# A change to a kernel

A Trainium2 kernel in raw Bass. Each change is traced through the code before it is run; then its result is given, and at the end why.

## The inputs

From the reference program:

~~~python
D_MODEL = 1024
BATCH = 1
SEQ = 256
DEPTH = 2
N_MIXERS = 2
N_A_LAYERS = (DEPTH + 1) // 2
N_B_LAYERS = DEPTH // 2
EPS = 1e-6
D_FF = ((8 * D_MODEL // 3 + 127) // 128) * 128
A_DK = 128
A_DV = 128
A_HEADS = D_MODEL // A_DK
A_CONV = 4
A_CHUNK = 64
B_HD = 64
B_HEADS = D_MODEL // B_HD
B_KV_HEADS = 4
B_WINDOW = 128
B_BLOCK = 128
DEPTH_2 = 1
HEAD_DIM = 64
ATTN_Q_HEADS = D_MODEL // (2 * HEAD_DIM)
ATTN_KV_HEADS = ATTN_Q_HEADS // 4
ATTN_GROUP = ATTN_Q_HEADS // ATTN_KV_HEADS
ATTN_WIDTH = ATTN_Q_HEADS * HEAD_DIM
KV_WIDTH = ATTN_KV_HEADS * HEAD_DIM
WINDOW = 128
BLOCK = 128
ROPE_THETA = 500000.0
ROT_DIM = HEAD_DIM // 4
RWKV_HEADS = D_MODEL // (2 * HEAD_DIM)
RWKV_WIDTH = RWKV_HEADS * HEAD_DIM
DECAY_RANK = 64
ICLR_RANK = 64
GATE_RANK = 128
N_BRANCH = 2
D_FF_2 = 4 * D_MODEL
PLE_DIM = 256
NORM_EPS = 1e-6
GN_EPS = 64e-5
O_Q = 0
O_K = O_Q + ATTN_WIDTH
O_V = O_K + KV_WIDTH
O_RWKV = O_V + KV_WIDTH
O_GATE = O_RWKV + RWKV_COLS
_drawn_inputs = setup_inputs
def setup_inputs(seed=0):
    out = dict(first_inputs(seed))
    for name, value in second_inputs(seed + 1).items():
        if name != "x":
            out[name + "_2"] = value
    return out
def setup_inputs(seed=0):
    import zlib
    import numpy as np
    out = dict(_drawn_inputs(seed))
    spreads = {}
    factors = {'ffn1_norm': 3.741,
     'ffn2_norm': 4.946,
     'a_out_norm': 4.998,
     'b_sinks': 8.577,
     'q_norm_2': 8.0,
     'k_norm_2': 8.0,
     'sink_2': 8.0,
     'w2_2': 4.435,
     'k_k_2': 4.038,
     'k_a_2': 3.266,
     'lnx_w_2': 3.857,
     'lnx_b_2': 8.0,
     'norm_ple_2': 26.328,
     'b_b_in': 6.519,
     'b_b_out': 6.877}
    for name, (base, spread) in spreads.items():
        noise = np.random.default_rng([zlib.crc32(name.encode()), seed]).standard_normal(out[name].shape)
        drawn = base * np.exp(spread * noise) if base else spread * noise
        out[name] = __import__('jax').numpy.asarray(drawn.astype(out[name].dtype))
    for name, factor in factors.items():
        out[name] = (out[name] * factor).astype(out[name].dtype)
    return out
~~~

## The kernel

This version passes the check below. Parts that the changes do not touch are left out, as marked.

~~~python
import numpy as np
import concourse.bass as bass
from concourse import mybir
F32 = mybir.dt.float32
F32R = mybir.dt.float32r
U32 = mybir.dt.uint32
ALU = mybir.AluOpType
ACT = mybir.ActivationFunctionType
AX = mybir.AxisListType
P = 128
T = 256
NB = T // P
D = 1024
KD = D // P
# ... lines 15 to 28 left out
CONST_PARTS = [
    ("ident", P), ("ones", P), ("ones_head", P), ("upto", P), ("rotate", P), ("cos", T), ("sin", T),
    ("strict_up", P), ("neg_low", P), ("band_prev", T), ("band_first", T), ("band_last", T), ("tiny", 4),
]
MASK_PARTS = [("mask_fwd", 4 * P), ("mask_bwd", 4 * P), ("merge", LEVELS * P), ("merge_t", LEVELS * P)]
def _places(parts):
    where, cols = {}, 0
    for name, n in parts:
        where[name] = (cols, cols + n)
        cols += n
    return where, cols
CONST_AT, CONST_COLS = _places(CONST_PARTS)
MASK_AT, MASK_COLS = _places(MASK_PARTS)
def constants():
# ... lines 43 to 45 left out
    c["ident"] = p == f
# ... lines 47 to 59 left out
        for half in (0, 8):
# ... lines 61 to 63 left out
    up, upi, lo, loi = p < f, p <= f, p > f, p >= f
    c["strict_up"] = up
    c["mask_fwd"] = np.concatenate([up, upi, up, upi], 1)
    c["mask_bwd"] = np.concatenate([up, loi, lo, loi], 1)
# ... lines 68 to 97 left out
N_ROWS_A, N_ROWS_B = _rows()
JOBS = [("gu0", "narrow", 11), ("down0", "wide", 11), ("a_in", "narrow", 8), ("a_out", "wide", 4),
        ("gu1", "narrow", 11), ("down1", "wide", 11), ("gu2", "narrow", 11), ("down2", "wide", 11),
        ("b_in", "narrow", 3), ("b_out", "wide", 4), ("gu3", "narrow", 11), ("down3", "wide", 11),
        ("in2", "narrow", 9), ("up_attn", "wide", 2), ("up_rwkv", "wide", 2), ("out2", "wide", 4),
        ("ff1", "narrow", 8), ("ff2", "wide", 16), ("ple", "wide", 1), ("ple_gate", "wide", 4)]
PIECE_OF, FILL_OF, COUNT_OF = {}, {}, {}
_p = _f = 0
for _name, _kind, _n in JOBS:
    PIECE_OF[_name], FILL_OF[_name], COUNT_OF[_name] = _p, _f, _n
# ... lines 108 to 114 stand in the diff
    def take(self, name, shape, dt=F32):
        n = 1
        for x in shape[1:]:
            n *= x
        n *= 1 if dt == mybir.dt.uint8 else 4
        t = self.nc.alloc_sbuf_tensor_at(name, list(shape), dt, offset=self.at)
        self.at += -(-n // 32) * 32
        assert self.at <= self.end, (name, self.at, self.end)
        return t
class Chain:
    def __init__(self, eng, sem):
        self.eng, self.sem, self.n, self.turn = eng, sem, 0, 0
# ... lines 127 to 130 left out
def repeat(eng, n, body, chain=None, links=0):
    if n == 0:
        return
    if n == 1:
        body(0)
        return
    start = chain.n if chain else 0
    with eng.Fori(0, n) as i:
        if chain:
            chain.turn = i * links
        body(i)
    if chain:
        assert chain.n - start == links, (chain.n - start, links)
        chain.turn, chain.n = 0, start + links * n
def build(nc, A, out, stop=None):
# ... lines 146 to 150 left out
    xT = fixed.take("xT", [P, KD, T])
    cst = fixed.take("cst", [P, CONST_COLS])
    msk = fixed.take("msk", [P, MASK_COLS], mybir.dt.uint8)
    cols = fixed.take("cols", [P, 2 * P])
    bcast = fixed.take("bcast", [P, 40])
    p_hi = fixed.take("p_hi", [P, 2, T], F32R)
    p_lo = fixed.take("p_lo", [P, 2, T], F32R)
# ... lines 158 to 162 left out
    full3 = fixed.take("full3", [P, 3, 2, T])
    h_at = fixed.at
    h_hi = fixed.take("h_hi", [P, KD, T], F32R)
    h_lo = fixed.take("h_lo", [P, KD, T], F32R)
    arena = fixed.at
    end = 229344
    m = Map(nc, arena, end)
    g_hi = m.take("g_hi", [P, NF, T], F32R)
    g_lo = m.take("g_lo", [P, NF, T], F32R)
    act2 = m.take("act2", [P, 2, 2, T])
    full2 = m.take("full2", [P, 2, 2, T])
    m = Map(nc, arena, end)
    rows = m.take("rows", [P, 2, P])
    x_tok = m.take("x_tok", [P, NB, D])
    p_tok = m.take("p_tok", [P, NB, 2 * P])
    mask_f32 = m.take("mask_f32", [P, MASK_COLS])
    m = Map(nc, arena, end)
    y_tok = m.take("y_tok", [P, NB, D])
    def constant(name):
        a, b = CONST_AT[name]
        return cst[:, a:b]
    def mask8(name):
        a, b = MASK_AT[name]
        return msk[:, a:b]
    def column(name, i=0):
        if name in ROWS_A:
            return cols[:, ROWS_A[name][0] + i:ROWS_A[name][0] + i + 1]
        return cols[:, P + ROWS_B[name][0] + i:P + ROWS_B[name][0] + i + 1]
    ident = constant("ident")
# ... lines 192 to 195 left out
    D_ps = nc.alloc_psum_tensor("dense_ps", [P, 4, 512], F32)
    M_ps = nc.alloc_psum_tensor("mixer_ps", [P, 4, 512], F32)
    sems = {}
    def sem(name):
        if name not in sems:
            sems[name] = nc.alloc_semaphore(name)
        return sems[name]
    def alone(eng):
        eng.nop().then_inc(sem("passed"), 1)
# ... lines 205 to 207 left out
    piece_used = sem("piece_used")
    half_filled = sem("half_filled")
    dense_drained = sem("dense_drained")
    sq_ready = sem("sq_ready")
    sq_folded = sem("sq_folded")
    sq_summed = sem("sq_summed")
    gate_scaled = sem("gate_scaled")
    ss_ready = sem("ss_ready")
    rstd_ready = sem("rstd_ready")
# ... lines 217 to 223 stand in the diff
    gated = {"gu0": ("ffn1_w_gu", 0), "gu1": ("ffn2_w_gu", 0), "gu2": ("ffn1_w_gu", 1), "gu3": ("ffn2_w_gu", 1)}
    downs = {"down0": ("ffn1_w_down", 0), "down1": ("ffn2_w_down", 0), "down2": ("ffn1_w_down", 1),
             "down3": ("ffn2_w_down", 1)}
    others = {"a_in": "a_w_in", "a_out": "a_w_out", "b_in": "b_w_in", "b_out": "b_w_out", "in2": "w_in_2",
              "up_attn": "w_up_attn_2", "up_rwkv": "w_up_rwkv_2", "out2": "w_out_2", "ff1": "w_ff1_2",
              "ff2": "w_ff2_2", "ple": "w_ple_2", "ple_gate": "w_ple_gate_2"}
    STAGES = ["start", "ffn0", "mixer_a", "ffn1", "ffn2", "mixer_b", "ffn3", "final_norm", "hybrid",
              "ffn4", "ple", "finish"]
    if stop:
        STAGES = STAGES[:STAGES.index(stop) + 1] + ["finish"]
    jobs_of = {"ffn0": ["gu0", "down0"], "mixer_a": ["a_in", "a_out"], "ffn1": ["gu1", "down1"],
               "ffn2": ["gu2", "down2"], "mixer_b": ["b_in", "b_out"], "ffn3": ["gu3", "down3"],
               "hybrid": ["in2", "up_attn", "up_rwkv", "out2"], "ffn4": ["ff1", "ff2"],
# ... lines 237 to 239 left out
    pieces_of = {n: 2 * c if k == "narrow" else c for n, k, c in JOBS}
    n_pieces = PIECE_OF[jobs[-1]] + pieces_of[jobs[-1]] if jobs else 0
    NORM = {"ffn0": 0, "mixer_a": 1, "ffn1": 2, "ffn2": 3, "mixer_b": 4, "ffn3": 5, "final_norm": 6,
            "hybrid": 7, "ffn4": 8, "ple": 9}
    NORM_COL = {"ffn0": ("ffn1_norm", 0), "mixer_a": ("mix_norm", 0), "ffn1": ("ffn2_norm", 0),
# ... lines 245 to 247 left out
    BEFORE = {"mixer_a": "down0", "ffn1": "a_out", "ffn2": "down1", "mixer_b": "down2", "ffn3": "b_out",
# ... lines 249 to 251 left out
    for j in ("gu0", "gu1", "gu2", "gu3", "ff1"):
        chunk_of[j] = n_chunks
        n_chunks += COUNT_OF[j]
    LATE_SCALE = [s for s in STAGES if s in ("ffn0", "ffn1", "ffn2", "mixer_b", "ffn3", "hybrid", "ffn4")]
    stage_of = {j: s for s, js in jobs_of.items() for j in js}
    wide_jobs = [n for n, k, _ in JOBS if k == "wide"]
    x_ready = sem("x_ready")
    x_final = sem("x_final")
    def x_ready_at(stage):
        return 1 if stage == "ffn0" else 2
# ... lines 262 to 265 left out
    def wait_half(eng, job, e):
        if e == 0:
            eng.wait_ge(half_filled, wide_jobs.index(job) + 1)
        else:
            eng.wait_ge(piece_used, PIECE_OF[job] + pieces_of[job])
# ... lines 271 to 340 left out
    def inverse_pe(pe, nt_of, x, xt, y, ready, batch, last):
        for lv in range(LEVELS):
# ... lines 343 to 354 left out
            for half in range(2):
                pe.wait_ge(y_kept, 12 * batch + 2 * (lv - 1) + half + 1)
                pe.wait_ge(inv_up, 14 * batch + 2 * (lv - 1) + half + 1)
                for s_ in range(4 * half, 4 * half + 4):
# ... lines 359 to 361 left out
                    if lv < LEVELS - 1 or s_ % 4 in range(*last[1]):
                        end_ = pe.matmul(D_ps[:, half, o_], y[:, s_, :], xt[:, s_, :], start=True, stop=True)
# ... lines 364 to 369 left out
    def inverse_dve(dve, nt4_of, x, xt, batch, last):
        for lv in range(LEVELS):
            for half in range(2):
# ... lines 373 to 377 left out
                for i, (out_, name) in enumerate(((x, "merge"), (xt, "merge_t"))):
# ... lines 379 to 383 left out
                    else:
                        data = (banks(half, 1, D_ps) if i else banks(2 + half, 1))[:, a:b, :]
# ... lines 386 to 390 left out
    def mixer_a_pe(pe, run_narrow, wide):
# ... lines 392 to 399 left out
        for b in range(NB):
            last = pe.transpose(M_ps[:, 1, 16 * b:16 * b + 16], ba_fm[:, P * b:P * b + P], ident[0:16, 0:16])
# ... lines 402 to 405 left out
        pe.wait_ge(dense_drained, 2 + FILL_OF["a_in"] + COUNT_OF["a_in"])
        def group(g):
# ... lines 408 to 415 left out
            for h in range(HG):
                for b in range(NB):
                    pe.transpose(banks(0, 2)[:, 2 * h + b, :], kn[:, h, P * b:P * b + P], ident)
                    last = pe.transpose(banks(2, 2)[:, 2 * h + b, :], v_now[:, h, P * b:P * b + P], ident)
# ... lines 420 to 427 left out
            for h in range(HG):
                for b in range(NB):
                    kb = kn[:, h, P * b:P * b + P]
                    pe.matmul(banks(2, 2)[:, 2 * h + b, :], kb, kb, start=True, stop=True)
                    last = pe.matmul(banks(0, 2, D_ps)[:, 2 * h + b, :], kb, qn[:, h, P * b:P * b + P],
# ... lines 433 to 469 left out
    def mixer_a_act(act, link, narrow, splits):
        f0 = FILL_OF["a_in"]
        def conv(c, q):
# ... lines 473 to 477 left out
            for i in range(4):
                ps = D_ps[:, 2 * ((f0 + q) % 2) + i // 2, T * (i % 2):T * (i % 2) + T]
                w = cols[:, bass.ds(P + ROWS_B["a_w_conv"][0] + 72 + i + 4 * c, 1)]
# ... lines 481 to 535 left out
    def mixer_a_pool(pool):
        def group(g):
# ... lines 538 to 540 left out
            pool.tensor_copy(inv_t[:, :, :], over_mid(ident, 8)).then_inc(a_init, 1)
# ... lines 542 to 550 left out
    def mixer_a_dve(dve, link, narrow, splits, split_act):
# ... lines 552 to 554 left out
        split_act(ba_raw[:, :, :], ba_hi[:, :, 0:16], ba_lo[:, :, 0:16]).then_inc(ba_ready, 1)
        def conv(c, q):
# ... lines 557 to 565 left out
            last.then_inc(dense_drained, 1)
            dve.wait_ge(dense_drained, 2 + f0 + c + 1)
            dve.nop().then_inc(a_conv, 1)
        narrow("a_in", conv, 2, 0, 6)
        def z(c, q):
            dve.wait_ge(a_z, c + 1)
            zc = z_gate[:, 4 * c:4 * c + 4, :]
            dve.tensor_scalar(zc, zc, column("a_out_norm"), None, ALU.mult).then_inc(dense_drained, 1)
# ... lines 574 to 590 left out
        dve.nop().then_inc(a_gate[5], 1)
        dve.nop().then_inc(a_free, 1)
# ... lines 593 to 642 left out
        for half in range(2):
            k4 = slice(4 * half, 4 * half + 4)
            split_act(qkv[:, 16 + 4 * half:20 + 4 * half, :], o_hi[:, k4, :], o_lo[:, k4, :]).then_inc(a_osplit, 2)
# ... lines 646 to 699 left out
    def att_dve(dve, link, groups, small_, buf, sink, o_hi_, o_lo_, split_act, base):
# ... lines 701 to 716 left out
        for n, g in enumerate(groups):
# ... lines 718 to 728 left out
            split_act(o_, o_hi_[:, k2, t_], o_lo_[:, k2, t_]).then_inc(att_out, 1)
# ... lines 730 to 757 left out
    def mixer_b_dve(dve, link, narrow, splits, split_act, before_norm, by_rms):
        f0 = FILL_OF["b_in"]
        def body(c, q):
            ps = D_ps[:, 2 * ((f0 + q) % 2):2 * ((f0 + q) % 2) + 2, :].rearrange("p a (k t) -> p (a k) t", t=T)
            dve.tensor_tensor(qkv_b[:, 4 * c:4 * c + 4, :], ps, by_rms(4), ALU.mult).then_inc(dense_drained, 1)
            dve.wait_ge(dense_drained, 2 + f0 + c + 1)
            for i in range(4):
                last = dve.tensor_scalar(qkv_b[:, 4 * c + i, :], qkv_b[:, 4 * c + i, :], column("b_b_in", 4 * c + i),
                                         None, ALU.add)
            last.then_inc(b_qkv, 1)
        narrow("b_in", body)
        dve.wait_ge(att_vturned, 1)
        dve.tensor_copy(v_tok_b[:, :, :, :], D_ps[:, 3, :].rearrange("p (u b i) -> p u b i", u=2, b=2)).then_inc(att_vtok, 1)
# ... lines 771 to 774 left out
        for e in range(2):
# ... lines 776 to 780 left out
            last.then_inc(dense_drained, 1)
# ... lines 782 to 861 left out
    def load_lora(act):
        act.wait_ge(x_ready, 2)
        act.dma_start(lora[0:64, :, :], A["w2_2"][0].rearrange("d r c -> r d c")).then_inc(lora_loaded, 16)
        act.dma_start(lora[64:128, :, :], A["a2_2"][0].rearrange("d r c -> r d c")).then_inc(lora_loaded, 16)
        act.dma_start(g2w[:, :], A["g2_2"][0]).then_inc(lora_loaded, 16)
    def hybrid_pe(pe, run_narrow, wide):
        run_narrow("in2")
        pe.wait_ge(dense_drained, 2 + FILL_OF["in2"] + COUNT_OF["in2"])
# ... lines 870 to 987 left out
    def hybrid_pool(pool):
        pool.wait_ge(x_ready, 2)
# ... lines 990 to 992 left out
        pool.wait_ge(dense_drained, 2 + FILL_OF["in2"] + 5)
        pool.tensor_tensor(zs[:, :, :], zp[:, :, 0:T], zp[:, :, 2:T + 2], ALU.add).then_inc(c_sum, 1)
        pool.wait_ge(piece_used, PIECE_OF["in2"] + 2 * COUNT_OF["in2"])
        pool.memset(gram[:, :, :], 0.0).then_inc(c_edge, 1)
        def tile(i):
# ... lines 998 to 1000 left out
            pool.tensor_copy(xt_r[:, :, :], over_mid(ident, 8)).then_inc(r_init, 1)
        repeat(pool, 4, tile)
    def hybrid_act(act, link, narrow, splits):
# ... lines 1004 to 1007 left out
        def gates_(c, q):
            act.wait_ge(dense_drained, 2 + f0 + 5 + c + 1)
# ... lines 1010 to 1072 left out
    def hybrid_dve(dve, link, narrow, splits, split_act, by_rms):
        f0 = FILL_OF["in2"]
        def keep(c, q):
            ps = D_ps[:, 2 * ((f0 + q) % 2):2 * ((f0 + q) % 2) + 2, :].rearrange("p a (k t) -> p (a k) t", t=T)
            if c == 0:
                dve.tensor_tensor(qk[:, 0:4, :], ps, by_rms(4), ALU.mult).then_inc(dense_drained, 1)
            elif c == 1:
                dve.tensor_tensor(qk[:, 4, :], ps[:, 0, :], rstd[:, :], ALU.mult)
                dve.tensor_tensor(v_c[:, 0, :], ps[:, 1, :], rstd[:, :], ALU.mult)
                dve.tensor_tensor(zp[:, 0:2, 1:T + 1], ps[:, 2:4, :], by_rms(2), ALU.mult).then_inc(dense_drained, 1)
            else:
                dve.tensor_tensor(zp[:, 4 * c - 6:4 * c - 2, 1:T + 1], ps, by_rms(4),
                                  ALU.mult).then_inc(dense_drained, 1)
# ... lines 1086 to 1088 left out
        def gates_(c):
            ps = D_ps[:, 2 * ((f0 + 5 + c) % 2):2 * ((f0 + 5 + c) % 2) + 2, :].rearrange("p a (k t) -> p (a k) t", t=T)
            dve.tensor_tensor(gts[:, 4 * c:4 * c + 4, :], ps, by_rms(4), ALU.mult).then_inc(dense_drained, 1)
# ... lines 1092 to 1102 left out
        for c in range(4):
            narrow("in2", lambda _c, q: gates_(c), 0, 5 + c, 1)
# ... lines 1105 to 1111 left out
        for i, (a, b) in enumerate([(0, 2), (2, 4), (4, 5)]):
# ... lines 1113 to 1118 left out
        att_dve(dve, link, groups_c, small_c, buf_c, lambda g: bcast[:, g["sink"]:g["sink"] + 4], ao_hi_c, ao_lo_c,
                split_act, len(groups_b))
# ... lines 1121 to 1123 left out
        dve.nop().then_inc(r_free, 1)
        def tile(i):
            def z(k):
                return zs[:, bass.ds(4 * k + i, 1), :].rearrange("p a t -> p (a t)")
            def col(name, k=0):
                at = ROWS_A[name][0] if name in ROWS_A else P + ROWS_B[name][0]
                return cols[:, bass.ds(at + 4 * k + i, 1)]
# ... lines 1131 to 1142 left out
            for d in range(2):
                for b in range(NB):
# ... lines 1145 to 1218 left out
        for k in range(2):
            k2 = slice(2 * k, 2 * k + 2)
            split_act(zs[:, k2, :], rw_hi[:, k2, :], rw_lo[:, k2, :]).then_inc(r_split, 1)
        dve.wait_ge(r_split, 2)
        splits(2)
        for job, which in (("up_attn", 0), ("up_rwkv", 1)):
            f0 = FILL_OF[job]
            dst = merged if which == 0 else branch
            for e in range(2):
                wait_half(dve, job, e)
                ps = D_ps[:, 2 * ((f0 + e) % 2):2 * ((f0 + e) % 2) + 2, :].rearrange("p a (k t) -> p (a k) t", t=T)
                k4 = slice(4 * e, 4 * e + 4)
                dve.tensor_tensor(dst[:, k4, :], ps, gts[:, 8 * which + 4 * e:8 * which + 4 * e + 4, :],
                                  ALU.mult).then_inc(dense_drained, 1)
            splits(2 if which == 0 else 0)
        dve.wait_ge(dense_drained, 2 + FILL_OF["up_rwkv"] + 2)
        for k in range(4):
            k2 = slice(2 * k, 2 * k + 2)
            link(dve.tensor_tensor(merged[:, k2, :], merged[:, k2, :], branch[:, k2, :], ALU.add))
            split_act(merged[:, k2, :], mg_hi[:, k2, :], mg_lo[:, k2, :]).then_inc(m_ready, 1)
        splits(3)
    def ple_act(act, link, splits):
        splits(5)
        f0 = FILL_OF["ple_gate"]
        for e in range(2):
            wait_half(act, "ple_gate", e)
            ps = D_ps[:, 2 * ((f0 + e) % 2):2 * ((f0 + e) % 2) + 2, :].rearrange("p a (k t) -> p (a k) t", t=T)
            act.activation(ple_gate[:, 4 * e:4 * e + 4, :], ps, ACT.Sigmoid).then_inc(p_gate, 1)
    def ple_dve(dve, link, splits, norm):
        f0 = FILL_OF["ple"]
        for e in range(2):
            wait_half(dve, "ple", e)
            ps = D_ps[:, 2 * ((f0 + e) % 2):2 * ((f0 + e) % 2) + 2, :].rearrange("p a (k t) -> p (a k) t", t=T)
            dve.tensor_copy(ple_out[:, 4 * e:4 * e + 4, :], ps).then_inc(dense_drained, 1)
        norm("ple")
        splits(4)
        for e in range(2):
# ... lines 1256 to 1258 left out
            dve.tensor_tensor(xT[:, k4, :], xT[:, k4, :], ple_gate[:, k4, :], ALU.add).then_inc(x_final, 1)
    with nc.Block() as block:
        @block.sync
        def _(sp):
            def load_piece(p, src0, src1, turn=0):
                slot = p % RAW_SLOTS
                if p >= RAW_SLOTS:
                    sp.wait_ge(lo_ready, p - RAW_SLOTS + 1 + RAW_SLOTS * turn)
# ... lines 1267 to 1276 left out
                sp.dma_start(d0, src0).then_inc(raw_loaded[slot], 16)
                sp.dma_start(d1, src1).then_inc(raw_loaded[slot], 16)
            def load_gated(job):
                name, layer = gated[job]
                w = A[name][layer].rearrange("(k p) (s n) -> p k s n", p=P, s=2)
                p0 = PIECE_OF[job]
                def chunk(c, j, turn):
                    for r in range(2):
                        cols_ = w[:, 4 * r:4 * r + 4, :, bass.ds(c * 2 * P, 2 * P)]
                        load_piece(p0 + 2 * j + r, cols_[:, :, 0, :], cols_[:, :, 1, :], turn)
                first = 1 if p0 == 0 else 0
                if first:
                    chunk(0, 0, 0)
                    chunk(1, 1, 0)
                    sp.dma_start(mask_f32[:, :], A["masks"]).then_inc(mask_loaded, 16)
# ... lines 1292 to 1296 left out
                repeat(sp, whole, turn)
                for c in range(2 * (whole + first), n):
                    chunk(c, c, 0)
            def load_narrow(job):
                w = A[others[job]][0].rearrange("(k p) n -> p k n", p=P)
                p0, n = PIECE_OF[job], COUNT_OF[job]
                def chunk(c, j, turn):
                    for r in range(2):
                        cols_ = w[:, 4 * r:4 * r + 4, bass.ds(c * 512, 512)]
                        load_piece(p0 + 2 * j + r, cols_[:, 0:2, :], cols_[:, 2:4, :], turn)
# ... lines 1307 to 1309 left out
                repeat(sp, n // 2, turn)
                for c in range(n // 2 * 2, n):
                    chunk(c, c, 0)
            def load_wide(job):
                name, layer = downs.get(job) or (others[job], 0)
                w = A[name][layer].rearrange("(k p) n -> k p n", p=P)
                p0, n = PIECE_OF[job], COUNT_OF[job]
                def turn(t):
                    for r in range(4):
                        k = 2 * r + 8 * t
                        load_piece(p0 + r, w[bass.ds(k, 1)].rearrange("a p n -> (a p) n"),
                                   w[bass.ds(k + 1, 1)].rearrange("a p n -> (a p) n"), t)
                repeat(sp, n // 4, turn)
                for r in range(n // 4 * 4, n):
                    load_piece(p0 + r, w[2 * r], w[2 * r + 1])
            def load_rows():
# ... lines 1326 to 1330 left out
                for name in list(ROWS_A) + list(ROWS_B):
                    which, at, n = rows_of(name)
                    if name == "b_b_in":
                        v = A[name][0, 0:1024].rearrange("(c s t d) -> c s t d", c=2, s=2, t=4)
                        for c in range(2):
                            for s in range(2):
                                sp.dma_start(rows[at + 4 * c:at + 4 * c + 4, which, 64 * s:64 * s + 64],
                                             v[c, s]).then_inc(in_loaded, 16)
                                count += 1
                        sp.dma_start(rows[at + 8:at + 12, which, :],
                                     A[name][0, 1024:1536].rearrange("(r e) -> r e", e=P)).then_inc(in_loaded, 16)
                        count += 1
                        continue
                    if name in ("q_norm_2", "k_norm_2"):
                        for s in range(2):
                            sp.dma_start(rows[at:at + 1, which, 64 * s:64 * s + 64], A[name]).then_inc(in_loaded, 16)
                            count += 1
                        continue
                    ap = A[name]
                    names = "abcd"[:len(ap.shape)]
                    flat = ap if len(ap.shape) == 1 else ap.rearrange(
                        " ".join(names) + " -> (" + " ".join(names) + ")")
# ... lines 1353 to 1364 stand in the diff
                at += n
            with nc.allow_non_contiguous_dma(reason="the last 16 columns of w_in"):
                sp.dma_start(ba_raw[:, :, :],
                             A["a_w_in"][0, :, 4096:4112].rearrange("(k p) n -> p k n", p=P)).then_inc(in_loaded, 16)
            for s in STAGES:
                for j in jobs_of.get(s, []):
                    {"gu": load_gated}.get(j[:2], load_wide if kind_of[j] == "wide" else load_narrow)(j)
            sp.wait_ge(out_kept, NB)
            for b in range(NB):
                sp.dma_start(out[0, b * P:(b + 1) * P, :], y_tok[:, b, :]).then_inc(out_stored, 16)
            sp.wait_ge(out_stored, 16 * NB)
        @block.tensor
        def _(pe):
# ... lines 1378 to 1381 left out
            def narrow(job):
                p0, f0 = PIECE_OF[job], FILL_OF[job]
                h0 = h_before(stage_of[job])
                def chunk(j, turn, first=False):
                    pair = (f0 + j) % 2
                    pe.wait_ge(dense_drained, f0 + j + 1 + 2 * turn)
                    for r in range(2):
                        p = p0 + 2 * j + r
                        pe.wait_ge(lo_ready, p + 1 + 4 * turn)
                        for k in range(4):
                            kt = 4 * r + k
                            if first and kt % 2 == 0:
                                pe.wait_ge(h_ready, h0 + kt // 2 + 1)
                            for nt in range(4):
                                def part(w):
                                    return w[:, p % 2, 512 * k + P * nt:512 * k + P * nt + P]
                                o = D_ps[:, 2 * pair + nt // 2, T * (nt % 2):T * (nt % 2) + T]
                                last = three(o, part(w_hi), part(w_lo), h_hi[:, kt, :], h_lo[:, kt, :],
                                             start=kt == 0 and nt % 2 == 0, stop=kt == KD - 1 and nt % 2 == 1)
                        if r == 0:
                            last.then_inc(piece_used, 1)
                            if first and stage_of[job] in LATE_SCALE:
                                norm(stage_of[job])
                    last.then_inc(piece_used, 1)
                return chunk
            def run_narrow(job):
                n = COUNT_OF[job]
                chunk = narrow(job)
# ... lines 1410 to 1418 left out
            def wide(job, mh, ml, ready=None):
                p0, f0, n = PIECE_OF[job], FILL_OF[job], COUNT_OF[job]
                pe.wait_ge(dense_drained, f0 + 2)
                for r in range(n):
                    p = p0 + r
# ... lines 1424 to 1430 left out
                    for k, nt in order:
                        kt = 2 * r + k
                        pair = (f0 + nt // 4) % 2
                        o = D_ps[:, 2 * pair + nt % 4 // 2, T * (nt % 2):T * (nt % 2) + T]
# ... lines 1435 to 1437 left out
                                     start=kt == 0 and nt % 2 == 0, stop=kt == 2 * n - 1 and nt % 2 == 1)
                        if final and k == 1 and nt == 3:
                            last.then_inc(half_filled, 1)
                    last.then_inc(piece_used, 1)
            def norm(stage):
# ... lines 1443 to 1459 stand in the diff
                    norm(s)
                if s in ("ffn0", "ffn1", "ffn2", "ffn3", "ffn4"):
                    up, down = jobs_of[s]
                    run_narrow(up)
                    wide(down, g_hi, g_lo, (g_ready, chunk_of[up]))
                elif s == "mixer_a":
                    mixer_a_pe(pe, run_narrow, wide)
                elif s == "mixer_b":
                    mixer_b_pe(pe, run_narrow, wide)
                elif s == "hybrid":
                    hybrid_pe(pe, run_narrow, wide)
                elif s == "ple":
                    wide("ple", p_hi, p_lo)
                    norm(s)
                    wide("ple_gate", h_hi, h_lo, (h_ready, h_before("ple")))
            pe.wait_ge(x_final, 2)
            for b in range(NB):
                for k in range(KD):
                    last = pe.transpose(M_ps[:, (k // 4) + 2 * b, P * (k % 4):P * (k % 4) + P],
                                        xT[:, k, P * b:P * b + P], ident)
                last.then_inc(out_turned, 1)
        @block.gpsimd
        def _(pool):
            pool.wait_ge(const_loaded, 16)
            pool.wait_ge(mask_loaded, 16)
            pool.tensor_copy(msk[:, :], mask_f32[:, :]).then_inc(mask_kept, 1)
            for s in STAGES[1:-1]:
                n = NORM[s]
                for half in range(2):
                    pool.wait_ge(sq_ready, 2 * n + half + 1)
                    k = 4 * half
                    pool.tensor_tensor(sq[:, k:k + 2, :], sq[:, k:k + 2, :], sq[:, k + 2:k + 4, :],
                                       ALU.add).then_inc(sq_folded, 1)
                    pool.wait_ge(sq_folded, 5 * n + 2 * half + 1)
                    pool.tensor_tensor(sq[:, k, :], sq[:, k, :], sq[:, k + 1, :], ALU.add).then_inc(sq_folded, 1)
                pool.wait_ge(sq_folded, 5 * n + 4)
                pool.tensor_tensor(sq[:, 0, :], sq[:, 0, :], sq[:, 4, :], ALU.add).then_inc(sq_summed, 1)
                pool.wait_ge(sq_summed, n + 1)
                pool.nop().then_inc(sq_folded, 1)
                if s == "mixer_a":
                    mixer_a_pool(pool)
                elif s == "hybrid":
                    hybrid_pool(pool)
        @block.scalar
        def _(act):
            link = Chain(act, sem("act_chain"))
            ahead = [0]
            def split_hi(turn=0, q=0):
# ... lines 1508 to 1511 left out
                if p >= SPLIT_SLOTS:
                    act.wait_ge(piece_used, p - SPLIT_SLOTS + 1 + 4 * turn)
                if p in HEAD_PIECES:
                    assert isinstance(turn, int)
# ... lines 1516 to 1520 left out
            def splits(n):
                n = min(n, n_pieces - ahead[0])
                def turn(t):
                    for q in range(4):
                        split_hi(t, q)
                repeat(act, n // 4, turn)
                ahead[0] += n // 4 * 4
                for _ in range(n % 4):
                    split_hi()
                    ahead[0] += 1
            def narrow(job, body, links=0, first=0, n=None):
                n, p0 = n or COUNT_OF[job], PIECE_OF[job] + 2 * first
                def turn(t):
                    for q in range(2):
                        split_hi(t, 2 * q)
                        split_hi(t, 2 * q + 1)
                        act.wait_ge(piece_used, p0 + 2 * q + 2 + 4 * t)
                        body(2 * t + q, q)
                repeat(act, n // 2, turn, link, links)
# ... lines 1540 to 1549 stand in the diff
                for half in range(2):
                    if fill is None:
                        act.wait_ge(x_ready, x_ready_at(stage))
                    else:
                        act.wait_ge(dense_drained, 2 + fill + half + 1)
                    act.activation(sq[:, 4 * half:4 * half + 4, :], xT[:, 4 * half:4 * half + 4, :],
                                   ACT.Square).then_inc(sq_ready, 1)
                    if half == 0 and stage in BEFORE:
                        splits(1)
# ... lines 1559 to 1562 left out
            act.wait_ge(const_loaded, 16)
            splits(2)
            for s in STAGES[1:-1]:
                norm(s)
                if s in ("ffn0", "ffn1", "ffn2", "ffn3", "ffn4"):
                    up, down = jobs_of[s]
                    f0 = FILL_OF[up]
                    def body(c, q):
                        act.wait_ge(gate_scaled, chunk_of[up] + c + 1)
                        act.activation(act2[:, q, :, :], act2[:, q, :, :], ACT.Silu).then_inc(act_ready, 1)
                    def body_relu(c, q):
                        act.wait_ge(dense_drained, 2 + f0 + c)
                        for b in range(2):
                            act.activation(act2[:, b, :, :],
# ... lines 1577 to 1583 stand in the diff
                elif s == "mixer_b":
                    mixer_b_act(act, link, narrow, splits)
                elif s == "hybrid":
                    hybrid_act(act, link, narrow, splits)
                elif s == "ple":
                    ple_act(act, link, splits)
            for b in range(NB):
# ... lines 1591 to 1594 left out
        def _(dve):
# ... lines 1596 to 1610 left out
            def splits(n):
                n = min(n, n_pieces - ahead[0])
                def turn(t):
                    for q in range(4):
                        split_lo(t, q)
                repeat(dve, n // 4, turn)
                ahead[0] += n // 4 * 4
                for _ in range(n % 4):
                    split_lo()
                    ahead[0] += 1
            def narrow(job, body, links=0, first=0, n=None):
                n, p0 = n or COUNT_OF[job], PIECE_OF[job] + 2 * first
                def turn(t):
                    for q in range(2):
                        split_lo(t, 2 * q)
                        split_lo(t, 2 * q + 1)
                        dve.wait_ge(piece_used, p0 + 2 * q + 2 + 4 * t)
                        body(2 * t + q, q)
                repeat(dve, n // 2, turn, link, 2 * links)
# ... lines 1630 to 1639 stand in the diff
            def times_w(stage, halves=(0, 1)):
                name, c0 = NORM_COL[stage]
                for j in [2 * e + i for e in halves for i in range(2)]:
                    for k in (2 * j, 2 * j + 1):
                        last = dve.tensor_scalar(full3[:, j % 3, k % 2, :], xT[:, k, :], column(name, c0 + k), None,
                                                 ALU.mult)
                    link(last)
                    split_act(full3[:, j % 3, :, :], h_hi[:, 2 * j:2 * j + 2, :],
                              h_lo[:, 2 * j:2 * j + 2, :]).then_inc(h_ready, 1)
            def norm(stage, to_h=True):
# ... lines 1650 to 1652 left out
                if stage in LATE_SCALE:
                    return
                if not to_h:
                    for k in range(KD):
                        last = dve.scalar_tensor_tensor(out=xT[:, k, :], in0=xT[:, k, :], scalar=column(name, c0 + k),
                                                        in1=rstd[:, :], op0=ALU.mult, op1=ALU.mult)
                    last.then_inc(x_ready, 1)
                    dve.wait_ge(x_ready, x_ready_at("hybrid"))
                    return
                for j in range(6):
                    last = None
                    if j >= 2:
                        i = j - 2
                        dve.tensor_tensor(h_lo[:, 2 * i:2 * i + 2, :], full3[:, i % 3, :, :],
                                          h_hi[:, 2 * i:2 * i + 2, :].bitcast(F32),
                                          ALU.subtract).then_inc(h_ready, 1)
                    if j < 4:
                        for k in (2 * j, 2 * j + 1):
                            last = dve.scalar_tensor_tensor(out=full3[:, j % 3, k % 2, :], in0=xT[:, k, :],
                                                            scalar=column(name, c0 + k), in1=rstd[:, :],
                                                            op0=ALU.mult, op1=ALU.mult)
                    if 1 <= j < 5:
                        i = j - 1
                        last = dve.tensor_copy(h_hi[:, 2 * i:2 * i + 2, :], full3[:, i % 3, :, :])
                    if last is not None:
                        link(last)
            def before_norm(stage, e):
                dve.wait_ge(dense_drained, 2 + fill_before(stage) + e + 1)
                times_w(stage, (e,))
            def next_stage(s):
                return STAGES[STAGES.index(s) + 1]
            def residual(job, scale):
                f0 = FILL_OF[job]
                for e in range(2):
                    pair = 2 * ((f0 + e) % 2)
                    wait_half(dve, job, e)
                    x2 = xT[:, 4 * e:4 * e + 4, :].rearrange("p k t -> p (k t)")
                    dve.scalar_tensor_tensor(out=x2, in0=D_ps[:, pair:pair + 2, :].rearrange("p a n -> p (a n)"),
                                             scalar=scale, in1=x2, op0=ALU.mult, op1=ALU.add).then_inc(dense_drained, 1)
                    if next_stage(stage_of[job]) in LATE_SCALE:
                        before_norm(next_stage(stage_of[job]), e)
# ... lines 1694 to 1712 stand in the diff
                if s != "ple":
                    norm(s, s != "final_norm")
                if s == "ffn0":
                    dve.wait_ge(mask_kept, 1)
                if s in ("ffn0", "ffn1", "ffn2", "ffn3", "ffn4"):
                    up, down = jobs_of[s]
                    f0, c0 = FILL_OF[up], chunk_of[up]
                    def body(c, q):
                        lower, upper = (D_ps[:, 2 * ((f0 + q) % 2) + i, :].rearrange("p (k t) -> p k t", t=T)
                                        for i in range(2))
                        dve.tensor_tensor(act2[:, q, :, :], lower, by_rms(2), ALU.mult).then_inc(gate_scaled, 1)
                        dve.tensor_tensor(full2[:, q, :, :], upper, by_rms(2), ALU.mult).then_inc(dense_drained, 1)
                        dve.wait_ge(dense_drained, 2 + f0 + c + 1)
                        dve.wait_ge(act_ready, chunk_of[up] + c + 1)
                        link(dve.tensor_tensor(full2[:, q, :, :], act2[:, q, :, :], full2[:, q, :, :], ALU.mult))
                        k = bass.ds(2 * c, 2)
                        split_act(full2[:, q, :, :], g_hi[:, k, :], g_lo[:, k, :]).then_inc(g_ready, 1)
                    def body_square(c, q):
                        for b in range(2):
                            dve.wait_ge(act_ready, chunk_of[up] + 2 * c + b + 1)
                            link(dve.tensor_tensor(full2[:, b, :, :], act2[:, b, :, :], by_rms(2), ALU.mult))
                            ins = dve.tensor_tensor(full2[:, b, :, :], full2[:, b, :, :], full2[:, b, :, :], ALU.mult)
                            if b:
                                ins.then_inc(dense_drained, 1)
                                dve.wait_ge(dense_drained, 2 + f0 + c + 1)
                            else:
                                link(ins)
# ... lines 1740 to 1746 stand in the diff
                    residual(down, 1.0 if up == "ff1" else 0.5)
                elif s == "mixer_a":
                    mixer_a_dve(dve, link, narrow, splits, split_act)
                    residual("a_out", 1.0)
                elif s == "mixer_b":
                    mixer_b_dve(dve, link, narrow, splits, split_act, before_norm, by_rms)
                elif s == "hybrid":
                    hybrid_dve(dve, link, narrow, splits, split_act, by_rms)
                    residual("out2", 1.0)
                elif s == "ple":
                    ple_dve(dve, link, splits, norm)
            if STAGES[-2] != "ple":
                dve.wait_ge(dense_drained, 2 + FILL_OF[jobs[-1]] + 2)
                dve.nop().then_inc(x_final, 2)
# ... lines 1761 to 1766 left out
def kernel(**inputs):
# ... lines 1768 to 1772 left out
    A = {k[3:]: nc.dram_tensor(k, a.shape, mybir.dt.from_np(a.dtype), kind="ExternalInput").ap()
         for k, a in arrays.items()}
    out = nc.dram_tensor("out_0", (1, T, D), F32, kind="ExternalOutput").ap()
    build(nc, A, out)
    r = run_bass_kernel_spmd(nc, [arrays], core_ids=[0])
    return r.results[0]["out_0"]
~~~

## The check

Each version is built for the chip and then run in the instruction-level simulator with its race detector on. The run must end, and the outputs must be finite and agree with the reference within bounds. A version can fail by a data race, a semaphore race, a deadlock, NaN or inf, wrong values, a read of memory that it has not written, or a refusal by the build. The simulator fills memory that was never written with NaN and refuses most reads of bytes that still belong to an earlier tile.

## Change 1, to the kernel above

~~~diff
--- before.py
+++ after.py
@@ -108,7 +108,7 @@
     _p += 2 * _n if _kind == "narrow" else _n
     _f += _n if _kind == "narrow" else 2
 PIECES = _p
-IN_DMAS = 36
+IN_DMAS = 34
 class Map:
     def __init__(self, nc, at, end):
         self.nc, self.at, self.end = nc, at, end
@@ -217,7 +217,7 @@
     h_ready = sem("h_ready")
     act_ready = sem("act_ready")
     g_ready = sem("g_ready")
-    const_loaded, in_loaded = sem("const_loaded"), sem("in_loaded")
+    x_loaded, const_loaded, in_loaded = sem("x_loaded"), sem("const_loaded"), sem("in_loaded")
     start_turned = sem("start_turned")
     mask_loaded, mask_kept = sem("mask_loaded"), sem("mask_kept")
     out_turned, out_kept, out_stored = sem("out_turned"), sem("out_kept"), sem("out_stored")
@@ -1353,12 +1353,13 @@
                     sp.dma_start(rows[at:at + n, which, :], flat.rearrange("(r e) -> r e", e=P)).then_inc(in_loaded, 16)
                     count += 1
                 return count
+            for b in range(NB):
+                sp.dma_start(x_tok[:, b, :], A["x"][0, b * P:(b + 1) * P, :]).then_inc(x_loaded, 16)
             sp.dma_start(cst[:, :], A["consts"]).then_inc(const_loaded, 16)
             for b in range(NB):
-                sp.dma_start(x_tok[:, b, :], A["x"][0, b * P:(b + 1) * P, :]).then_inc(in_loaded, 16)
                 sp.dma_start(p_tok[:, b, :], A["p_2"][0, 0, b * P:(b + 1) * P, :]).then_inc(in_loaded, 16)
             n_rows = load_rows()
-            assert n_rows == IN_DMAS - 9, n_rows
+            assert n_rows == IN_DMAS - 7, n_rows
             at = 0
             for name, n in (("a_A_log", 8), ("a_dt_bias", 8), ("b_sinks", 16), ("sink_2", 8)):
                 sp.dma_start(bcast[:, at:at + n], A[name].to_broadcast((P, n))).then_inc(in_loaded, 16)
@@ -1443,17 +1444,18 @@
                 pe.wait_ge(sq_summed, NORM[stage] + 1)
                 pe.matmul(M_ps[:, 0, 0:T], ones, sq[:, 0, :], start=True, stop=True).then_inc(ss_ready, 1)
             pe.wait_ge(const_loaded, 16)
-            pe.wait_ge(in_loaded, 16 * IN_DMAS)
+            pe.wait_ge(x_loaded, 16 * NB)
             for b in range(NB):
                 for k in range(KD):
                     bank = M_ps if k < 4 else D_ps
                     last = pe.transpose(bank[:, k % 4, P * b:P * b + P], x_tok[:, b, P * k:P * k + P], ident)
             last.then_inc(start_turned, 1)
+            pe.wait_ge(in_loaded, 16 * IN_DMAS)
             for b in range(NB):
                 for k in range(2):
-                    pe.transpose(D_ps[:, k, T + P * b:T + P * b + P], p_tok[:, b, P * k:P * k + P], ident)
+                    pe.transpose(M_ps[:, k, T + P * b:T + P * b + P], p_tok[:, b, P * k:P * k + P], ident)
             for i, n in enumerate((N_ROWS_A, N_ROWS_B)):
-                last = pe.transpose(D_ps[:, 2 + i, T:T + n], rows[0:n, i, :], ident[0:n, 0:n])
+                last = pe.transpose(M_ps[:, 2 + i, T:T + n], rows[0:n, i, :], ident[0:n, 0:n])
             last.then_inc(start_turned, 1)
             for s in STAGES[1:-1]:
                 if s not in LATE_SCALE and s != "ple":
@@ -1540,10 +1542,10 @@
                 ahead[0] += n // 2 * 4
                 if n % 2:
                     split_hi(0, 0)
+                    act.wait_ge(piece_used, p0 + 2 * n)
+                    body(n - 1, (n - 1) % 2)
                     split_hi(0, 1)
                     ahead[0] += 2
-                    act.wait_ge(piece_used, p0 + 2 * n)
-                    body(n - 1, (n - 1) % 2)
             def norm(stage):
                 n = NORM[stage]
                 fill = fill_before(stage)
@@ -1577,7 +1579,12 @@
                                            D_ps[:, 2 * ((f0 + q) % 2) + b, :].rearrange("p (k t) -> p k t", t=T),
                                            ACT.Relu).then_inc(act_ready, 1)
                     act.preload_act_table(ACT.Silu)
-                    narrow(up, body if up != "ff1" else body_relu)
+                    if up == "ff1":
+                        narrow(up, body_relu, 0, 0, 6)
+                        for c in (6, 7):
+                            narrow(up, lambda _c, _q: body_relu(c, c % 2), 0, c, 1)
+                    else:
+                        narrow(up, body)
                     splits(pieces_of[down] - 1)
                 elif s == "mixer_a":
                     mixer_a_act(act, link, narrow, splits)
@@ -1630,10 +1637,10 @@
                 ahead[0] += n // 2 * 4
                 if n % 2:
                     split_lo(0, 0)
+                    dve.wait_ge(piece_used, p0 + 2 * n)
+                    body(n - 1, (n - 1) % 2)
                     split_lo(0, 1)
                     ahead[0] += 2
-                    dve.wait_ge(piece_used, p0 + 2 * n)
-                    body(n - 1, (n - 1) % 2)
             def split_act(full, hi, lo):
                 link(dve.tensor_copy(hi, full))
                 return dve.tensor_tensor(lo, full, hi.bitcast(F32), ALU.subtract)
@@ -1694,19 +1701,20 @@
                 splits(1)
             def by_rms(n):
                 return over_mid(rstd[:, :], n)
+            dve.wait_ge(start_turned, 1)
+            dve.tensor_copy(xT[:, 0:4, :], M_ps[:, :, 0:T])
+            dve.tensor_copy(xT[:, 4:8, :], D_ps[:, :, 0:T]).then_inc(x_ready, 1)
+            dve.wait_ge(x_ready, 1)
+            dve.nop().then_inc(dense_drained, 2)
             dve.wait_ge(start_turned, 2)
-            for half, bank in enumerate((M_ps, D_ps)):
-                last = dve.tensor_copy(xT[:, 4 * half:4 * half + 4, :], bank[:, :, 0:T])
-            last.then_inc(x_ready, 1)
-            link(dve.tensor_copy(cols[:, 0:N_ROWS_A], D_ps[:, 2, T:T + N_ROWS_A]))
-            link(dve.tensor_copy(cols[:, P:P + N_ROWS_B], D_ps[:, 3, T:T + N_ROWS_B]))
-            link(dve.tensor_copy(full3[:, 0, :, :], D_ps[:, 0:2, T:2 * T]))
-            split_act(full3[:, 0, :, :], p_hi[:, :, :], p_lo[:, :, :]).then_inc(dense_drained, 2)
-            dve.wait_ge(dense_drained, 2)
-            if "ffn0" in LATE_SCALE:
-                dve.wait_ge(x_ready, 1)
-                times_w("ffn0")
-            splits(2)
+            dve.tensor_copy(cols[:, 0:N_ROWS_A], M_ps[:, 2, T:T + N_ROWS_A])
+            link(dve.tensor_copy(cols[:, P:P + N_ROWS_B], M_ps[:, 3, T:T + N_ROWS_B]))
+            times_w("ffn0", (0,))
+            splits(1)
+            times_w("ffn0", (1,))
+            splits(1)
+            link(dve.tensor_copy(full3[:, 0, :, :], M_ps[:, 0:2, T:2 * T]))
+            link(split_act(full3[:, 0, :, :], p_hi[:, :, :], p_lo[:, :, :]))
             for s in STAGES[1:-1]:
                 if s == "hybrid":
                     times_w(s)
@@ -1740,7 +1748,9 @@
                             k = bass.ds(4 * c + 2 * b, 2)
                             split_act(full2[:, b, :, :], g_hi[:, k, :], g_lo[:, k, :]).then_inc(g_ready, 1)
                     if up == "ff1":
-                        narrow(up, body_square, 5)
+                        narrow(up, body_square, 5, 0, 6)
+                        for c in (6, 7):
+                            narrow(up, lambda _c, _q: body_square(c, c % 2), 0, c, 1)
                     else:
                         narrow(up, body, 2)
                     splits(pieces_of[down] - 1)
~~~

### Trace

1. The hunks in order.
- `IN_DMAS` goes from 36 to 34.
- New semaphore `x_loaded`.
- SP loads x before `cst`, counted on `x_loaded`. The row assert becomes `IN_DMAS - 7`.
- PE waits `x_loaded` 32 before the x transposes and `in_loaded` 544 after them. The p and row transposes move from `D_ps` to `M_ps` banks 0..3, columns T and up.
- ACT `narrow` tail: the body moves between the two splits. DVE gets the same change.
- ACT `ff1`: six chunks, then chunks 6 and 7 alone.
- DVE start: copies after `start_turned` 1, `dense_drained` raised by a nop, then cols, `times_w` by halves, and p last.
- DVE `ff1`: 6+1+1 chunks.

2. Counts. The old 36 minus 9 gave 27 row DMAs, the nine being 2 x, 2 p, 4 bcast and 1 `ba_raw`. Without the two x DMAs the total is 34, and 34 - 7 = 27. `x_loaded` reaches 32 = 16 * NB. Each wait asks for the full total, so partial DMA counts cannot satisfy it.

3. x path. PE reads `x_tok` after `x_loaded` 32 and `ident` after `const_loaded` 16. K-tiles 0..3 go to M_ps banks 0..3 and 4..7 to D_ps banks 0..3, columns 0..255. The last transpose raises `start_turned` to 1. TensorE matmuls complete in program order, so all sixteen are done. DVE then copies both halves and waits for `x_ready` 1 on the second copy. Only then does `dve.nop().then_inc(dense_drained, 2)` issue. A nop alone is no completion signal, but the wait before it closes that. D_ps is free when PE's first chunk passes `dense_drained` >= 1.

4. p and row bytes. p fills M_ps banks 0 and 1, columns 256..511; rows fill banks 2 and 3 from column 256. At most 128 row columns are used, so each fits its bank. DVE reads them after `start_turned` 2, from the same banks at the same columns. The names and offsets match.

5. Is the M_ps write ordered against the DVE copy? After `start_turned` = 1, DVE runs `dve.tensor_copy(xT[:, 0:4, :], M_ps[:, :, 0:T])`, reading banks 0, 1, 2 and 3 on all partitions. PE's next lines are `pe.wait_ge(in_loaded, 16 * IN_DMAS)` and `pe.transpose(M_ps[:, k, T + P * b:...` into banks 0 and 1, then 2 and 3. `in_loaded` is raised only by DMAs, and none of them waits for DVE. PE has no wait on `x_ready` or `dense_drained` here; the first `dense_drained` wait comes later, in `narrow`. So a PE write and a DVE read of the same bank and quadrants are unordered. The bytes are disjoint (0..255 against 256..511), but the Trainium skill's PSUM page says a TensorE write and a VectorE read of one bank and quadrant collide even at disjoint columns, and asks for semaphores by bank. The old code had no such pair: all transposes came before `start_turned` 2, and DVE read nothing before that. In time the many small DMAs probably finish after the copy, which narrows the window without ordering it.

6. Is the later p read safe? PE's `norm("ffn0")` writes `M_ps[:, 0, 0:T]` after r = 0 of the first chunk. Its waits include `sq_summed` 1 (from `x_ready` through ACT and Pool), `lo_ready` 1 and `h_ready` 2. Those cover `times_w("ffn0", (0,))` and the first `splits(1)`. DVE still has `times_w` for half 1, another `splits(1)`, then `tensor_copy(full3[:, 0, :, :], M_ps[:, 0:2, T:2 * T])`, which reads bank 0. Nothing makes the norm matmul wait for that copy. The old code read p from D_ps and raised `dense_drained` afterwards. This is a second unordered pair on bank 0, and here the timing is closer: 48 matmuls against roughly ten DVE operations. The values stored in PSUM survive, since a matmul with start clears bits and not data and the columns are disjoint.

7. DVE start dependencies. The second cols copy is linked, and the first precedes it on the in-order engine, so `column(...)` reads settled data. `times_w` uses full3[0], [1], then [2], [0]. The p copy overwrites full3[0] after the last h_lo subtract and a `splits(1)` on the same queue. `p_hi` and `p_lo` are linked before ffn0 and first read in ple, far later. `h_ready` rises by 4, as before. Arena overlays: g_hi writes come after `start_turned` 2 and `mask_kept`, so rows, x_tok, p_tok and mask_f32 have been read.

8. Tail reorder, n = 11. Before the last chunk its two pieces are already split, because the initial two keep splitting ahead by two. ACT does split_hi 0, waits `piece_used` p0 + 22, runs the body, then split_hi 1. DVE does split_lo 0, scales into `gate_scaled`, and ACT answers with `act_ready`. DVE's split_lo 1 needs ACT's split_hi 1, which follows a body needing only DVE's earlier `gate_scaled`. No cycle forms. For `in2` with n = 1, ACT's gates wait for DVE's drain, which DVE issues before split_lo 1; that also moves forward. The inner lines of split_hi and split_lo are left out.

9. ff1. Six chunks take 12 pieces and the two singles 2 each, 16 in all. Chunk 6 waits PIECE + 12 + 2 and chunk 7 PIECE + 14 + 2. The lambda is called at once, so c is right; q = c % 2 gives the correct pair. `body_square` links three times for b = 0 and twice for b = 1, so 5 per chunk and 10 per turn match `2 * links`. Singles do not enter the loop chain.

10. Weighing. Counts, values and progress hold. The faults are the bank sharing in steps 5 and 6. Step 5 is met first: no chain of waits orders PE's M_ps transposes against DVE's M_ps copy on any schedule. The open doubt is whether the checker judges by ordering and bank, or only by overlapping bytes or moments; under the latter the version would run through with right values. The forecast is a race report on M_ps.

Verdict before the run: it fails with a data race (chance of passing: 42 in 100).

### Result

The version failed with a data race.

~~~text
PsumBankConflict: PSUM bank conflict (core 0): PE WRITE(mixer_ps) and the earlier DVE READ(mixer_ps) both use PSUM bank 4, partitions 0-31, and nothing orders them: the earlier instruction is DVE instruction #1 and engine PE is only synchronized with DVE instructions through #0.
Prior Instruction I-11739 : DVE TensorCopy wait:S[start_turned]>=1 out=[dt.float32@xT_52_set:[[2048, 128], [1, 1024]]] in=[dt.float32@mixer_ps_set:[[2048, 128], [512, 4], [1, 256]]] 
Current Instruction I-1272 :  PE Matmult wait:S[in_loaded]>=544 out=[dt.float32@mixer_ps_set+256:[[2048, 128], [1, 128]]] in=[dt.float32@cst_53_set:[[2180, 128], [1, 128]], dt.float32@p_tok_72_set:[[512, 128], [1, 128]]] start_tensor_calc=True stop_tensor_calc=True is_transpose=True tile_size=(128, 128) tile_position=(0, 0) 
~~~

## Trying a fix

Step 5 names it: DVE TensorCopy I-11739 reads mixer_ps bank 4 (`M_ps` bank 0), while PE Matmult I-1272, waiting only for `in_loaded` 544, writes it. PE must wait for `x_ready` 1. Step 6's pair needs a wait too: the norm matmul after DVE's p read.

~~~diff
--- before.py
+++ after.py
@@ -220,4 +220,5 @@
     x_loaded, const_loaded, in_loaded = sem("x_loaded"), sem("const_loaded"), sem("in_loaded")
     start_turned = sem("start_turned")
+    p_start_split = sem("p_start_split")
     mask_loaded, mask_kept = sem("mask_loaded"), sem("mask_kept")
     out_turned, out_kept, out_stored = sem("out_turned"), sem("out_kept"), sem("out_stored")
@@ -1442,4 +1443,5 @@
                     last.then_inc(piece_used, 1)
             def norm(stage):
+                pe.wait_ge(p_start_split, 1)
                 pe.wait_ge(sq_summed, NORM[stage] + 1)
                 pe.matmul(M_ps[:, 0, 0:T], ones, sq[:, 0, :], start=True, stop=True).then_inc(ss_ready, 1)
@@ -1452,4 +1454,5 @@
             last.then_inc(start_turned, 1)
             pe.wait_ge(in_loaded, 16 * IN_DMAS)
+            pe.wait_ge(x_ready, 1)
             for b in range(NB):
                 for k in range(2):
@@ -1715,5 +1718,6 @@
             splits(1)
             link(dve.tensor_copy(full3[:, 0, :, :], M_ps[:, 0:2, T:2 * T]))
-            link(split_act(full3[:, 0, :, :], p_hi[:, :, :], p_lo[:, :, :]))
+            split_act(full3[:, 0, :, :], p_hi[:, :, :], p_lo[:, :, :]).then_inc(p_start_split, 1)
+            dve.wait_ge(p_start_split, 1)
             for s in STAGES[1:-1]:
                 if s == "hybrid":
~~~

`x_ready` 1 comes from DVE's second copy, behind the `M_ps` read in queue order, so both start reads precede the p transposes. `p_start_split` follows the p read and holds back the norm matmul. DVE reaches it after two `splits(1)`, likely needing only ACT's initial splits, so no cycle is seen. One semaphore is added. The remaining risk is another fault hidden behind the first, in left-out lines or in the reordered tails. Chance of passing: 82 in 100.

The patched version failed with a data race.

~~~text
RaceCondition: Single-core race (core 0)
WRITE(full3_63) without proper synchronization with prior op READ(full3_63) which is DVE instruction #21, but this WRITE is only synchronized with DVE instructions through #20.
Prior Instruction I-11783 : DVE TensorTensor wait:S[dve_chain]>=9 out=[dt.float32r@h_lo_65_set+1536:[[2048, 128], [1, 512]]] in=[dt.float32@full3_63_set:[[1536, 128], [1, 512]], dt.float32@h_hi_64_set+1536:[[2048, 128], [1, 512]]] op=AluOpType.subtract  update:S[h_ready]++1
Current Instruction I-11786 : DVE TensorCopy out=[dt.float32@full3_63_set:[[1536, 128], [1, 512]]] in=[dt.float32@mixer_ps_set+256:[[2048, 128], [512, 2], [1, 256]]]  update:S[dve_chain]++1
~~~

### A second try, on top of the first

The `mixer_ps` conflict is gone, so the first cause stands; its patch stopped short of a fault that was hidden, and step 7's queue argument does not satisfy the detector. In `times_w("ffn0", (1,))`, j = 3 uses `full3[:, 0, :, :]`, and its last instruction, TensorTensor I-11783, DVE #21, reads it, writes `h_lo` from offset 1536 and raises `h_ready` to 4. Its wait, `dve_chain` 9, covers only DVE through #20. DVE itself never waits for that `h_ready` count, and TensorCopy I-11786 then writes p over the same 512 elements. The change moved p behind `times_w`; formerly p came first and DVE waited for its split. A repair must let DVE wait for `h_ready` 4 before the p copy; that keeps p last.

~~~diff
--- before.py
+++ after.py
@@ -1717,4 +1717,5 @@
             times_w("ffn0", (1,))
             splits(1)
+            dve.wait_ge(h_ready, 4)
             link(dve.tensor_copy(full3[:, 0, :, :], M_ps[:, 0:2, T:2 * T]))
             split_act(full3[:, 0, :, :], p_hi[:, :, :], p_lo[:, :, :]).then_inc(p_start_split, 1)
~~~

The four subtractions of the two `times_w` calls raise `h_ready` to exactly 4, the last being I-11783, so the wait orders its read before the p write. All four increments precede the wait on DVE and depend on nothing after it, so no deadlock arises. Later DVE increments follow the wait. What may still surface is a fault in the reordered `narrow` tails or the 6+1+1 chunks of `ff1`, whose split lines are partly left out. Chance of passing: 82 in 100.

The patched version passed the check.

The passing run confirms that the added waits together satisfy the detector; it was not run on a chip. The patch cures the reported pairs and keeps p last. It gives up the overlap of PE's p and row transposes with DVE's x copies, `D_ps` copy included. `p_start_split` waits for the whole p split, although the bank needs only the read, and no run tested that wait alone. The first try's account of `splits(1)` rested on left-out lines. The second try's "must" is too strict: a wait for the increment of a later DVE compute instruction, made before the p copy, would also cover the subtraction. VectorE's queue is strict FIFO and a split stands between the read and the p copy, so nothing printed shows that a chip would spoil this read; the last wait is shown only to satisfy the detector.

## Why change 1 failed

Two rules decide the case. The first is in the Trainium skill's PSUM page: a TensorE write and a VectorE read of one bank × quadrant need ordering even at disjoint columns. In the passing kernel every start transpose preceded the last `start_turned` increment, and DVE waited for 2 before reading. On a chip an overlap in time raises `PSUM_COLLISION` and can spoil the read. The DMA wait does not exclude that overlap (not run).

The second is the detector's, and the second run showed it: a VectorE copy from elsewhere over bytes that an earlier VectorE instruction reads needs a wait that covers that reader, or an explicit drain. Queue order alone is not accepted. The old start met it because p was copied to `full3` first, and DVE waited for `dense_drained` 2, raised by p's split, before `times_w` reused the buffer. With p last, the reader is the final subtraction of `times_w`, and DVE needs a wait that covers it, such as one for its increment or for that of a later DVE compute instruction, or an explicit drain.

The trace in hindsight. Step 5 decided the first fault and holds. Recounted: 27 + 7 = 34 DMAs, a wait of 544, 16 pieces in `ff1`, 10 links per turn. Step 10's open doubt is settled: for two engines in PSUM the checker judges by bank and quadrant and by ordering, not by overlapping bytes. Its statement that the faults are those of steps 5 and 6 was incomplete. Step 7 closed the reuse of `full3[0]` by queue order, which it describes rightly but which the detector does not accept: the last `h_lo` subtraction was not waited for, and the `splits(1)` between did not help. The patched version adds `dve.wait_ge(h_ready, 4)`. Step 6's second pair appears in no message; the first try ordered it before any run could report it. Step 6's 48 matmuls rest on the left-out `three`, and step 8 leaves the split bodies unseen, though the patched version passed with the reordered tails.

To carry over. When one start-up hand-off is split in two so that a reader begins earlier, list every PSUM bank the early reader touches and look for a wait that keeps the producer's remaining writes out of those banks, even at other columns. When a copy is moved behind other users of its buffer, look for a wait that covers the last of those users, even on the same engine; where they share an engine, a wait for a later compute instruction of that engine covers them too.
